# A change to a kernel

A Trainium2 kernel in Tile. Each change is traced through the code before it is run; then its result is given, and at the end why.

## The inputs

From the reference program:

~~~python
D_MODEL = 1024
BATCH = 1
SEQ = 512
DEPTH = 2
GRID_W = 64
CTX_LEN = 256
N_MIXERS = 3
N_HEADS = 16
N_KV_HEADS = 4
HEAD_DIM = 64
Q_PER_KV = N_HEADS // N_KV_HEADS
WINDOW = 128
ATTN_BLOCK = 128
ATTN_SCALE = HEAD_DIM ** -0.5
ROPE_BASE = 10000.0
ROPE_FREQS = HEAD_DIM // 4
CHUNK = 128
GMLP_WIDTH = D_MODEL
GMLP_GROUPS = 8
GMLP_GROUP_DIM = GMLP_WIDTH // GMLP_GROUPS
CONV_WIDTH = 3
N_EXPERTS = 16
N_EXPERT_GROUPS = 4
EXPERTS_PER_GROUP = N_EXPERTS // N_EXPERT_GROUPS
TOP_K = 2
D_EXPERT = 512
MOE_BLOCK = 128
ALPHA = (2 * DEPTH) ** 0.25
BETA = (8 * DEPTH) ** -0.25
LN_EPS = 1e-5
kernel_name = "hybrid_dit_interleaved_moe"
_drawn_inputs = setup_inputs
def setup_inputs(seed: int = 0) -> dict:
    key = jax.random.key(seed)
    keys = jax.random.split(key, 32)
    kgen = (keys[i] for i in range(32))
    D = D_MODEL
    def nrm(shape, scale):
        return jax.random.normal(next(kgen), shape, jnp.float32) * scale
    n_a = len(range(0, DEPTH, N_MIXERS))
    n_b = len(range(1, DEPTH, N_MIXERS))
    n_c = len(range(2, DEPTH, N_MIXERS))
    qkv_width = (N_HEADS + 2 * N_KV_HEADS) * HEAD_DIM
    return {
        "x": nrm((BATCH, SEQ, D), 1.0),
        "c": nrm((BATCH, D), 1.0),
        "ctx": nrm((BATCH, CTX_LEN, D), 1.0),
        "c_ctx": nrm((D,), 1.0),
        "w_mod": nrm((DEPTH, D, 6 * D), 0.5 * D ** -0.5),
        "b_mod": nrm((DEPTH, 6 * D), 0.02),
        "ln1_g": 1.0 + nrm((DEPTH, D), 0.02),
        "ln1_b": nrm((DEPTH, D), 0.02),
        "ln2_g": 1.0 + nrm((DEPTH, D), 0.02),
        "ln2_b": nrm((DEPTH, D), 0.02),
        "router_w": nrm((D, N_EXPERTS), D ** -0.5),
        "router_bias": nrm((N_EXPERTS,), 0.01),
        "moe_w1": nrm((DEPTH, N_EXPERTS, D, D_EXPERT), D ** -0.5),
        "moe_w3": nrm((DEPTH, N_EXPERTS, D, D_EXPERT), D ** -0.5),
        "moe_w2": nrm((DEPTH, N_EXPERTS, D_EXPERT, D), BETA * D_EXPERT ** -0.5),
        "a_w_qkv": nrm((n_a, D, qkv_width), D ** -0.5),
        "a_w_o": nrm((n_a, N_HEADS * HEAD_DIM, D), BETA * (N_HEADS * HEAD_DIM) ** -0.5),
        "a_sink": nrm((n_a, N_HEADS), 0.5),
        "b_w_in": nrm((n_b, D, 2 * GMLP_WIDTH), D ** -0.5),
        "b_b_in": nrm((n_b, 2 * GMLP_WIDTH), 0.02),
        "b_ln_g": 1.0 + nrm((n_b, GMLP_WIDTH), 0.02),
        "b_ln_b": nrm((n_b, GMLP_WIDTH), 0.02),
        "b_w_s": nrm((n_b, GMLP_GROUPS, CHUNK, CHUNK), 0.5 * CHUNK ** -0.5),
        "b_b_s": 1.0 + nrm((n_b, CHUNK, GMLP_GROUPS), 0.02),
        "b_w_out": nrm((n_b, GMLP_WIDTH, D), BETA * GMLP_WIDTH ** -0.5),
        "c_w_in": nrm((n_c, D, 3 * D), D ** -0.5),
        "c_w_conv": nrm((n_c, CONV_WIDTH, D), CONV_WIDTH ** -0.5),
        "c_w_out": nrm((n_c, D, D), BETA * D ** -0.5),
    }
def setup_inputs(seed=0):
    import zlib
    import numpy as np
    out = dict(_drawn_inputs(seed))
    spreads = {}
    factors = {'ctx': 5.907,
     'b_mod': 3.123,
     'a_sink': 64.0,
     'b_b_in': 8.0,
     'b_ln_g': 64.0,
     'b_ln_b': 64.0,
     'b_b_s': 38.935,
     'router_bias': 2.708}
    for name, (base, spread) in spreads.items():
        noise = np.random.default_rng([zlib.crc32(name.encode()), seed]).standard_normal(out[name].shape)
        drawn = base * np.exp(spread * noise) if base else spread * noise
        out[name] = jnp.asarray(drawn.astype(out[name].dtype))
    for name, factor in factors.items():
        out[name] = (out[name] * factor).astype(out[name].dtype)
    return out
~~~

## The kernel

This version passes the check below. Parts that the changes do not touch are left out, as marked.

~~~python
import math
from contextlib import ExitStack
import concourse.bass as bass
import concourse.tile as tile
from concourse import mybir
from concourse._compat import with_exitstack
F32 = mybir.dt.float32
F32R = mybir.dt.float32r
BF = mybir.dt.bfloat16
I32 = mybir.dt.int32
AF = mybir.ActivationFunctionType
OP = mybir.AluOpType
AX = mybir.AxisListType
ALPHA = 4.0 ** 0.25
EPS = 1e-5
D = 1024
T = 512
NT = 4
# ... lines 19 to 24 stand in the diff
def make_consts():
    import numpy as np
    a = np.zeros((128, C_END), np.float32)
    i = np.arange(128)
    a[:, C_ID:C_ID + 128] = np.eye(128)
    a[:, C_MP:C_MP + 128] = np.where(i[None, :] < i[:, None], NEG, 0.0)
# ... lines 31 to 48 left out
    a[:, C_MISC] = i
    a[:, C_MISC + 1:C_MISC + 5] = j[None, :]
    return a
@with_exitstack
def hybrid_kernel(ctx: ExitStack, tc: tile.TileContext, A, out, dbg=None, stop=None):
    nc = tc.nc
# ... lines 55 to 61 stand in the diff
    dr = ctx.enter_context(tc.tile_pool(name="dr", bufs=1, space=bass.MemoryType.DRAM))
    pass
    uid = [0]
    def nid():
        uid[0] += 1
        return uid[0]
    def slot(shape, dt=F32, nm="s"):
        return S.tile(shape, dt, name=f"{nm}{nid()}", tag="s")
    def xslot(shape, dt=F32, nm="x"):
        return XP.tile(shape, dt, name=f"{nm}{nid()}", tag="x")
    def psA():
        return ps.tile([128, 1024], F32, name=f"pa{nid()}", tag="A", bufs=2)
    def psB():
        return ps.tile([128, 512], F32, name=f"pb{nid()}", tag="B", bufs=2)
    def psT(dt=F32):
        return ps.tile([128, 512], dt, name=f"pt{nid()}", tag="T", bufs=2)
# ... lines 78 to 84 stand in the diff
    pieces += [("xT", j) for j in range(4)]
    pieces += [("qkv", j) for j in range(4, 12)]
    pieces += [("mod", 0, j) for j in range(16, 48)]
    pieces += [("mod", 1, j) for j in range(48)]
    pieces += [("wo", j) for j in range(8)]
# ... lines 90 to 100 left out
    pos = {p: i for i, p in enumerate(pieces)}
# ... lines 102 to 104 left out
    LS, LR = [4], [8]
    limit = [pos["moe", 0, E - 1, 11] + 1]
    def issue(n):
        while issued[0] < min(n, limit[0]):
            p = pieces[issued[0]]
            src = A[p[0]]
            for q in p[1:]:
                src = src[q]
            t = slot([128, 1024], F32, "raw")
            SP.dma_start(t, src)
            raws[p] = t
            issued[0] += 1
    def split(src):
        hi = slot([128, 1024], F32R, "wh")
        lo = slot([128, 1024], F32R, "wl")
        SC.copy(hi, src)
        V.tensor_sub(lo, src, hi.bitcast(F32))
        return hi, lo
# ... lines 123 to 133 left out
    def raw(*p):
        i = pos[p]
        used.add(i)
        issue(i + 1)
        return raws[p]
    def hl(*p):
        ensure_split(pos[p] + 1)
        return pairs[p]
    def adv(*p):
        i = pos[p]
        issue(i + 1 + LR[0])
        ensure_split(i + 1 + LS[0])
        issue(i + 1 + LS[0] + LR[0])
    cc = cst.tile([128, C_END], F32, name="cc")
# ... lines 148 to 154 stand in the diff
    rb = cst.tile([128, 16], F32, name="rb")
    SC.dma_start(rb, A["rbias"].to_broadcast([128, 16]))
    rw = cst.tile([128, 8, 16], F32, name="rw")
# ... lines 158 to 163 stand in the diff
    SC.activation(cs[:, :, 16:32], cvec[:, 8:16, None].to_broadcast([128, 8, 16]), AF.Silu)
    sel2 = cst.tile([128, 2], F32R, name="sel2")
    V.tensor_copy(sel2[:, 0:1], cc[:, C_SEL:C_SEL + 1])
    V.tensor_copy(sel2[:, 1:2], cc[:, C_SELX:C_SELX + 1])
    idr = cst.tile([128, 128], F32R, name="idr")
    V.tensor_copy(idr, idf)
# ... lines 170 to 173 left out
    iotab = cst.tile([128, 128], BF, name="iotab")
    V.tensor_copy(iotab, cc[:, C_IOTA:C_IOTA + 128])
    trib = cst.tile([128, 128], BF, name="trib")
    V.tensor_copy(trib, cc[:, C_TRI:C_TRI + 128])
    onesb = cst.tile([128, 128], BF, name="onesb")
    V.memset(onesb, 1.0)
    selr = cst.tile([128, 128], F32R, name="selr")
    V.tensor_copy(selr, cc[:, C_SEL:C_SEL + 128])
    nsink = cst.tile([128, 16], F32, name="nsink")
# ... lines 183 to 190 stand in the diff
        if j % 4 == 0:
            gacc[l] = psB()
        p = gacc[l]
        c0 = (j // 2 % 2) * 256
        for k in range(4):
            PE.matmul(p[32 * k:32 * k + 32, c0:c0 + 256], cs[:, (j % 2) * 4 + k, :], w[:, k * 256:(k + 1) * 256],
                      start=(j % 2 == 0), stop=(j % 2 == 1), skip_group_check=True)
        adv("mod", l, j)
        if j % 4 < 3:
            return
        n = j // 4
        ph = tt2([128, 512], F32R, "gph")
# ... lines 203 to 221 stand in the diff
            SC.dma_start(bm, A["bmod"][l:l + 1, n * 512:(n + 1) * 512])
            r = tt2([1, 512], F32, "gr")
            V.tensor_add(r, q[0:1, :], bm)
            row = l * 4 + (n - 4) // 2
            SC.dma_start(mdr[row:row + 1, (n % 2) * 512:(n % 2) * 512 + 512], r)
    def load_row(ap, nm="row", alloc=slot):
        t = alloc([128, D], F32, nm)
        SC.dma_start(t, ap.to_broadcast([128, D]))
        return t
# ... lines 231 to 248 stand in the diff
        hl("qkv", j)
    for a in range(4):
# ... lines 251 to 257 stand in the diff
        r = slice(i * 128, (i + 1) * 128)
        for j in range(4):
            wh, wl = hl(w, 4 * c + j)
            for kk in range(2):
                k = 2 * j + kk
                hh, hlo = h[k]
                o = slice(kk * 512, kk * 512 + 512)
                PE.matmul(p, hh[:, r], wh[:, o], start=(k == 0), stop=False)
                PE.matmul(p, hh[:, r], wl[:, o], start=False, stop=False)
                PE.matmul(p, hlo[:, r], wh[:, o], start=False, stop=(k == 7))
    def rope(p, t, nh):
        n = nh * 64
        t1 = tt2([128, 512], F32, "rp1")[:, :n]
        t2 = tt2([128, 512], F32, "rp2")[:, :n]
# ... lines 272 to 276 left out
        tv = t2.rearrange("p (h a b i) -> p h a b i", a=2, b=2, i=16)
# ... lines 278 to 305 left out
        V.tensor_tensor(kl, kv_, kh.bitcast(F32), op=OP.subtract)
# ... lines 307 to 319 left out
    LS[0], LR[0] = 4, 5
# ... lines 321 to 324 left out
        for _ in range(n):
# ... lines 326 to 356 left out
    OT = {}
    LR[0] = 6
    def att_unit(t, p, prev):
        lo, hi = max(t - 1, 0), min(t + 2, 4)
# ... lines 361 to 365 left out
        nm = small([128, 8], F32, "nm")
        sums = small([128, 8], F32, "sums")
        pv = att_pv(*prev) if prev else iter(())
        for j in range(8):
# ... lines 370 to 387 left out
            if j % 4 == 3:
                js = slice(j - 3, j + 1)
                es = small([128, 4], F32, "es")
# ... lines 391 to 396 left out
        for _ in pv:
            pass
        return P, list(range(lo, hi)) + [4, 5]
    def att_pv(t, p, P, kbs):
# ... lines 401 to 403 left out
        for i, kb in enumerate(kbs):
            tl = slot([128, 2, 512], F32, "PT")
            for a in range(2):
                pt = psT()
# ... lines 408 to 422 left out
        OT[t, p] = slot([128, 2, 512], F32R, "OT")
# ... lines 424 to 428 left out
            cur = att_unit(t, p, prev)
            prev = (t, p) + cur
            gem(8)
    for _ in att_pv(*prev):
        pass
# ... lines 434 to 440 stand in the diff
        mv = small([128, 2], F32, "mv")
# ... lines 442 to 506 stand in the diff
        si = ss[:, :, :, None].to_broadcast([128, 4, 4, 4])
        V.tensor_tensor(gt, sj, si, op=OP.is_gt)
        V.tensor_tensor(eq, sj, si, op=OP.is_equal)
        V.tensor_tensor(eq, eq, pair[:, None, :, :].to_broadcast([128, 4, 4, 4]), op=OP.mult)
        V.tensor_add(gt, gt, eq)
# ... lines 512 to 520 stand in the diff
        ge = small([128, 4, 4], F32, "rge")
        gj = gs[:, None, :].to_broadcast([128, 4, 4])
        gi = gs[:, :, None].to_broadcast([128, 4, 4])
        V.tensor_tensor(gg, gj, gi, op=OP.is_gt)
        V.tensor_tensor(ge, gj, gi, op=OP.is_equal)
        V.tensor_mul(ge, ge, pair)
        V.tensor_add(gg, gg, ge)
        rg = small([128, 4], F32, "rrg")
# ... lines 529 to 591 stand in the diff
        GP.indirect_dma_start(out=xg, out_offset=None, in_=hdr,
                              in_offset=bass.IndirectOffsetOnAxis(ap=gi, axis=0),
                              bounds_check=T - 1, oob_is_err=False)
        return xg
    def to_xT(xg):
        xt = [slot([128, 8, 128], F32R, "xt") for _ in range(2)]
        for a in range(2):
            pt = psT()
            for k in range(4):
                c = (a * 4 + k) * 128
                PE.transpose(pt[:, k * 128:(k + 1) * 128], xg[:, c:c + 128], idf)
            d = slice(a * 4, a * 4 + 4)
            pv = pt.rearrange("p (k n) -> p k n", k=4)
            SC.copy(xt[0][:, d, :], pv)
            V.tensor_sub(xt[1][:, d, :], pv, xt[0][:, d, :].bitcast(F32))
        return xt
    def gemm1(xt, get, adv):
        p = psA()
        for k in range(8):
            w = get(k)
            for a, b in ((0, 0), (0, 1), (1, 0)):
                for n in range(2):
                    ns = slice(n * 512, n * 512 + 512)
                    PE.matmul(p[:, ns], xt[a][:, k, :], w[b][:, ns], start=(k == 0 and a + b == 0),
                              stop=(k == 7 and a == 1))
            adv(k)
        return p
    def glu(p):
        s = tt2([128, 512], F32, "si")
        SC.activation(s, p[:, :512], AF.Silu)
        V.tensor_mul(s, s, p[:, 512:])
        return s
    def to_hT(s):
        pt = psT()
        for k in range(4):
            PE.transpose(pt[:, k * 128:(k + 1) * 128], s[:, k * 128:(k + 1) * 128], idf)
        hh = tt2([128, 512], F32R, "hh")
        hlo = tt2([128, 512], F32R, "hl")
# ... lines 630 to 637 stand in the diff
            for a, b in ((0, 0), (0, 1), (1, 0)):
                for n in range(2):
# ... lines 640 to 669 stand in the diff
            p = gemm1(xt, lambda j: hl("moe", l, e, j), lambda j: adv("moe", l, e, j))
            s = glu(p)
            if e + 1 < E:
                xt = to_xT(xg)
# ... lines 674 to 679 left out
    def overflow_plan(l):
        R = RT[l]
# ... lines 682 to 686 left out
        V.tensor_scalar(ov, pp, 128.5, None, op0=OP.is_gt)
# ... lines 688 to 694 left out
        V.tensor_reduce(cum, q, axis=AX.X, op=OP.add)
# ... lines 696 to 704 left out
        V.tensor_reduce(jb[:, 0:7], L, axis=AX.X, op=OP.add)
        V.tensor_sub(jb[:, 0:7], iota7, jb[:, 0:7])
        V.tensor_scalar(jb[:, 0:7], jb[:, 0:7], 1.0, -128.0, op0=OP.add, op1=OP.mult)
        ints = small([128, 8], I32, "oint", 1)
        V.tensor_copy(ints[:, 0:7], eb[:, 0:7])
        V.tensor_copy(ints[:, 7:8], cum[:, 15:16])
# ... lines 711 to 738 stand in the diff
            V.tensor_tensor(q, R["key"], e1[:, None, :].to_broadcast([128, 4, 16]), op=OP.mult)
            kb = small([128, 4], F32, "okb", 1)
            V.tensor_reduce(kb, q, axis=AX.X, op=OP.add)
            V.tensor_scalar(kb, kb, R["jb"][:, b:b + 1], None, op0=OP.add)
            ab = small([128, 4, 8], BF, "oab", 1)
            for t in range(4):
                q8 = tt2([128, 8, 16], F32, "oq8")
                V.tensor_tensor(q8, R["aux"][:, t].rearrange("p e c -> p c e"),
                                e1[:, None, :].to_broadcast([128, 8, 16]), op=OP.mult)
# ... lines 748 to 750 left out
            p = psB()
            for t in range(4):
                oh = small([128, 128], BF, "oh", 6)
                V.tensor_scalar(oh, iotab, kb[:, t:t + 1], None, op0=OP.is_equal)
                PE.matmul(p[:, 0:8], oh, ab[:, t, :], start=(t == 0), stop=(t == 3))
# ... lines 756 to 886 stand in the diff
    r = {}
    c = np.ascontiguousarray
    r["x"] = c(g["x"][0].reshape(4, 128, D))
    r["xT"] = c(g["x"][0].T.reshape(4, 2, 128, T).transpose(0, 2, 1, 3).reshape(4, 128, 1024))
    r["cT"] = c(g["ctx"][0].T.reshape(2, 4, 128, 256).transpose(0, 2, 1, 3).reshape(2, 128, 1024))
    r["cvec"] = c(np.concatenate([g["c"][0].reshape(8, 128).T, g["c_ctx"].reshape(8, 128).T], 1))
# ... lines 893 to 899 stand in the diff
    r["rbias"] = c(g["router_bias"].reshape(1, 16))
    r["sink"] = c(g["a_sink"].reshape(1, 16))
    w = g["a_w_qkv"][0].reshape(4, 2, 128, 3, 512)[:, :, :, [2, 0, 1]]
    r["qkv"] = c(w.transpose(3, 0, 2, 1, 4).reshape(12, 128, 1024))
    w = g["a_w_o"][0].reshape(2, 2, 4, 64, 1024).transpose(0, 2, 1, 3, 4).reshape(4, 2, 128, 2, 512)
    r["wo"] = c(w.transpose(3, 0, 2, 1, 4).reshape(8, 128, 1024))
    moe = np.empty((2, E, 12, 128, 1024), np.float32)
# ... lines 907 to 922 left out
def kernel(**inputs):
# ... lines 924 to 927 left out
    A = {k: nc.dram_tensor("in_" + k, a.shape, mybir.dt.from_np(a.dtype), kind="ExternalInput").ap()
# ... lines 929 to 934 left out
~~~

## The check

Each version is built for the chip and then run in the instruction-level simulator with its race detector on. The run must end, and the outputs must be finite and agree with the reference within bounds. A version can fail by a data race, a semaphore race, a deadlock, NaN or inf, wrong values, a read of memory that it has not written, or a refusal by the build. The simulator fills memory that was never written with NaN and refuses most reads of bytes that still belong to an earlier tile. Tile gives a tile its slot at its first write; tiles of one tag take their slots in the order in which the code first writes them, while other ready work may be reordered; a deadlock over slots is found when the kernel is built.

## Change 1, to the kernel above

~~~diff
--- before.py
+++ after.py
@@ -19,6 +19,7 @@
 E = 16
 NEG = -1.0e30
 OOB = 16384.0
+NS = 36
 C_ID, C_MP, C_MN, C_COS, C_SIN, C_IOTA, C_TRI, C_SEL, C_SELX, C_T16, C_PAIR, C_MISC = (
     0, 128, 256, 384, 640, 896, 1024, 1152, 1280, 1408, 1664, 1680)
 C_END = 1712
@@ -55,7 +56,7 @@
     dbg = dbg or {}
     V, SC, PE, GP, SP = nc.vector, nc.scalar, nc.tensor, nc.gpsimd, nc.sync
     cst = ctx.enter_context(tc.tile_pool(name="cst", bufs=1))
-    S = ctx.enter_context(tc.tile_pool(name="s", bufs=36))
+    S = ctx.enter_context(tc.tile_pool(name="s", bufs=NS))
     XP = ctx.enter_context(tc.tile_pool(name="xp", bufs=6))
     sm = ctx.enter_context(tc.tile_pool(name="sm", bufs=1))
     ps = ctx.enter_context(tc.tile_pool(name="ps", bufs=2, space=bass.MemoryType.PSUM))
@@ -78,7 +79,7 @@
     def small(shape, dt=F32, nm="m", bufs=2):
         return sm.tile(shape, dt, name=f"{nm}_{nid()}", tag=nm, bufs=bufs)
     def tt2(shape, dt=F32, nm="t"):
-        return sm.tile(shape, dt, name=f"{nm}_{nid()}", tag="t2", bufs=10)
+        return sm.tile(shape, dt, name=f"{nm}_{nid()}", tag="t2", bufs=9)
     dump = lambda name, ap: SP.dma_start(dbg[name], ap) if name in dbg else None
     pieces = [("mod", 0, j) for j in range(16)]
     pieces += [("cT", 0), ("cT", 1)] + [("qkv", j) for j in range(4)]
@@ -148,7 +149,7 @@
     SC.dma_start(cc, A["consts"])
     cvec = cst.tile([128, 16], F32, name="cvec")
     SC.dma_start(cvec, A["cvec"])
-    bcol = cst.tile([128, 2, 16], F32, name="bcol")
+    bcol = cst.tile([128, 2, 32], F32, name="bcol")
     SC.dma_start(bcol, A["bcol"])
     sinkv = cst.tile([128, 16], F32, name="sinkv")
     SC.dma_start(sinkv, A["sink"].to_broadcast([128, 16]))
@@ -158,6 +159,10 @@
     SC.dma_start(rw, A["rw"])
     binu = cst.tile([128, 8], F32, name="binu")
     SC.dma_start(binu, A["binu"])
+    lncol = cst.tile([128, 2, 4, 8], F32, name="lncol")
+    SC.dma_start(lncol, A["lncol"])
+    onesf = cst.tile([128, 128], F32, name="onesf")
+    GP.memset(onesf, 1.0)
     idf = cc[:, C_ID:C_ID + 128]
     cs = cst.tile([128, 8, 32], F32, name="cs")
     SC.activation(cs[:, :, 0:16], cvec[:, 0:8, None].to_broadcast([128, 8, 16]), AF.Silu)
@@ -183,8 +188,8 @@
     V.tensor_scalar(nsink, sinkv, -1.0, None, op0=OP.mult)
     mdr = dr.tile([8, D], F32, name="mdr")
     hdr = dr.tile([T, D], F32, name="hdr")
-    ydr = dr.tile([2 * T, D], F32, name="ydr")
-    mcol = [cst.tile([128, 16, 2], F32, name=f"mcol{l}") for l in range(2)]
+    zdr = [dr.tile([T, D], F32, name=f"zdr{l}") for l in range(2)]
+    mcol = [cst.tile([128, 32, 2], F32, name=f"mcol{l}") for l in range(2)]
     gacc = {}
     def gemv(l, j):
         w = raw("mod", l, j)
@@ -203,19 +208,21 @@
         pl = tt2([128, 512], F32R, "gpl")
         SC.copy(ph, p)
         V.tensor_sub(pl, p, ph.bitcast(F32))
-        q = psT()
-        if n < 4:
+        if n in (0, 1, 2, 3, 6, 7, 8, 9):
+            q = psT()
             for c in range(4):
                 PE.matmul(q[:, 2 * c:2 * c + 2], ph[:, c * 128:(c + 1) * 128], sel2, start=(c == 0), stop=False,
                           skip_group_check=True)
                 PE.matmul(q[:, 2 * c:2 * c + 2], pl[:, c * 128:(c + 1) * 128], sel2, start=False, stop=True,
                           skip_group_check=True)
-            m = mcol[l][:, n * 4:n * 4 + 4, :]
+            c0 = (n if n < 4 else n - 2) * 4
+            m = mcol[l][:, c0:c0 + 4, :]
             V.tensor_tensor(m, q[:, 0:8].rearrange("p (c t) -> p c t", t=2),
-                            bcol[:, l, n * 4:n * 4 + 4, None].to_broadcast([128, 4, 2]), op=OP.add)
-            if n >= 2:
+                            bcol[:, l, c0:c0 + 4, None].to_broadcast([128, 4, 2]), op=OP.add)
+            if n in (2, 3, 8, 9):
                 V.tensor_scalar(m, m, 1.0, None, op0=OP.add)
-        else:
+        if n >= 4:
+            q = psT()
             PE.matmul(q, selr, ph, start=True, stop=False)
             PE.matmul(q, selr, pl, start=False, stop=True)
             bm = tt2([1, 512], F32, "gb")
@@ -231,18 +238,19 @@
     LS[0], LR[0] = 4, 14
     for j in range(16):
         gemv(0, j)
-    dump("mcol", mcol[0].rearrange("p a b -> p (a b)"))
-    def hsplit(src, hi, lo, l, k, col, n):
+    dump("mcol", mcol[0][:, 0:16].rearrange("p a b -> p (a b)"))
+    def hsplit(src, hi, lo, k, col, n):
+        g, b = mcol[0][:, 8 + k, col:col + 1], mcol[0][:, k, col:col + 1]
         tmp = tt2([128, 512], F32, "ht")[:, :n]
-        V.tensor_scalar(tmp, src, mcol[l][:, 8 + k, col:col + 1], mcol[l][:, k, col:col + 1], op0=OP.mult, op1=OP.add)
-        SC.activation(hi, src, AF.Identity, bias=mcol[l][:, k, col:col + 1], scale=mcol[l][:, 8 + k, col:col + 1])
+        V.tensor_scalar(tmp, src, g, b, op0=OP.mult, op1=OP.add)
+        SC.activation(hi, src, AF.Identity, bias=b, scale=g)
         V.tensor_sub(lo, tmp, hi.bitcast(F32))
     cT, hT = {}, {}
     for a in range(2):
         cr = raw("cT", a)
         hi, lo = slot([128, 4, 256], F32R, "cTh"), slot([128, 4, 256], F32R, "cTl")
         for k in range(4):
-            hsplit(cr[:, k * 256:(k + 1) * 256], hi[:, k, :], lo[:, k, :], 0, a * 4 + k, 1, 256)
+            hsplit(cr[:, k * 256:(k + 1) * 256], hi[:, k, :], lo[:, k, :], a * 4 + k, 1, 256)
             cT[a * 4 + k] = (hi[:, k, :], lo[:, k, :])
         adv("cT", a)
     for j in range(4):
@@ -251,7 +259,7 @@
         xr = raw("xT", a)
         hi, lo = slot([128, 2, 512], F32R, "hTh"), slot([128, 2, 512], F32R, "hTl")
         for k in range(2):
-            hsplit(xr[:, k * 512:(k + 1) * 512], hi[:, k, :], lo[:, k, :], 0, a * 2 + k, 0, 512)
+            hsplit(xr[:, k * 512:(k + 1) * 512], hi[:, k, :], lo[:, k, :], a * 2 + k, 0, 512)
             hT[a * 2 + k] = (hi[:, k, :], lo[:, k, :])
         issue(pos["xT", a] + 1 + LR[0])
     def proj(p, h, i, w, c):
@@ -434,7 +442,7 @@
     gem(96)
     [dump(f"OT{t}{p}", OT[t, p].bitcast(F32).rearrange("p b c -> p (b c)")) for t in range(4) for p in range(2)]
     if stop == "attn": return
-    def ln_hat(z, dst):
+    def ln_stats(z):
         st = small([128, 2, 6], F32, "st")
         for i in range(2):
             V.bn_stats(st[:, i, :], z[:, i * 512:(i + 1) * 512])
@@ -442,65 +450,94 @@
         V.bn_aggr(mv, st)
         v = small([128, 1], F32, "nv")
         V.tensor_scalar(v, mv[:, 1:2], EPS, None, op0=OP.add)
-        sh = small([128, 1], I32, "nsh")
-        V.tensor_scalar(sh, v.bitcast(I32), 1, None, op0=OP.arith_shift_right)
         y = small([128, 1], F32, "ny")
-        V.tensor_scalar(y.bitcast(I32), sh, -1, 0x5F3759DF, op0=OP.mult, op1=OP.add)
+        yi = y.bitcast(I32)
+        V.tensor_scalar(yi, v.bitcast(I32), 1, None, op0=OP.arith_shift_right)
+        V.tensor_scalar(yi, yi, -1, 0x5F3759DF, op0=OP.mult, op1=OP.add)
         u = small([128, 1], F32, "nu")
-        for _ in range(4):
+        for _ in range(3):
             V.scalar_tensor_tensor(u, y, v, y, op0=OP.mult, op1=OP.mult)
             V.tensor_scalar(u, u, -0.5, 1.5, op0=OP.mult, op1=OP.add)
             V.tensor_mul(y, y, u)
         nmr = small([128, 1], F32, "nmr")
         V.scalar_tensor_tensor(nmr, mv[:, 0:1], -1.0, y, op0=OP.mult, op1=OP.mult)
-        SC.activation(dst, z, AF.Identity, bias=nmr, scale=y)
-    X = [xslot([128, D], F32, "x") for _ in range(4)]
-    for t in range(4):
-        SC.dma_start(X[t], A["x"][t])
+        return y, nmr
     RT = {}
     def ln1_rows(l):
         ga = load_row(mdr[l * 4:l * 4 + 1, :])
-        shf = load_row(mdr[l * 4 + 1:l * 4 + 2, :])
-        scf = load_row(mdr[l * 4 + 2:l * 4 + 3, :])
+        G = load_row(mdr[l * 4 + 2:l * 4 + 3, :])
+        B = load_row(mdr[l * 4 + 1:l * 4 + 2, :])
         g1 = load_row(A["ln1_g"][l:l + 1, :])
         b1 = load_row(A["ln1_b"][l:l + 1, :])
-        G = slot([128, D], F32, "row")
-        V.scalar_tensor_tensor(G, scf, 1.0, g1, op0=OP.add, op1=OP.mult)
-        V.scalar_tensor_tensor(scf, scf, 1.0, b1, op0=OP.add, op1=OP.mult)
-        V.tensor_add(scf, scf, shf)
-        return ga, g1, b1, G, scf
-    def out_proj(name, n, lh, z, ga, t):
+        t = slot([128, D], F32, "row")
+        GP.tensor_mul(t, G, b1)
+        GP.tensor_add(B, B, t)
+        GP.tensor_add(B, B, b1)
+        V.scalar_tensor_tensor(G, G, 1.0, g1, op0=OP.add, op1=OP.mult)
+        SC.mul(g1, g1, ALPHA)
+        SC.mul(b1, b1, ALPHA)
+        gc = small([128, 8], F32, "gc", 1)
+        bc = small([128, 8], F32, "bc", 1)
+        V.tensor_mul(gc, mcol[l][:, 24:32, 0], lncol[:, l, 0, :])
+        V.tensor_mul(bc, mcol[l][:, 24:32, 0], lncol[:, l, 1, :])
+        V.tensor_add(bc, bc, mcol[l][:, 16:24, 0])
+        rwg = small([128, 8, 16], F32, "rwg", 1)
+        V.tensor_tensor(rwg, rw, gc[:, :, None].to_broadcast([128, 8, 16]), op=OP.mult)
+        p = psT()
+        for k in range(8):
+            PE.matmul(p[:, 0:16], onesf, rwg[:, k, :], start=(k == 0), stop=(k == 7))
+        q = psT()
+        for k in range(8):
+            PE.matmul(q[:, 0:16], bc[:, k:k + 1].to_broadcast([128, 128]), rw[:, k, :], start=(k == 0), stop=(k == 7))
+        R = {}
+        R["rwg"] = rwg
+        R["se"] = small([128, 16], F32, "Rse", 1)
+        R["be"] = small([128, 16], F32, "Rbe", 1)
+        V.tensor_copy(R["se"], p[:, 0:16])
+        V.tensor_copy(R["be"], q[:, 0:16])
+        R["sel"] = small([128, 4, 16], BF, "Rsel", 1)
+        R["aux"] = small([128, 4, 16, 8], BF, "Raux", 1)
+        R["key"] = small([128, 4, 16], F32, "Rkey", 1)
+        R["gi"] = small([128, 16], I32, "Rgi", 1)
+        R["g"] = small([128, 16], F32, "Rg", 1)
+        GP.tensor_copy(R["aux"][:, :, :, 0], cc[:, C_MISC:C_MISC + 1, None].to_broadcast([128, 4, 16]))
+        GP.tensor_copy(R["aux"][:, :, :, 1], cc[:, C_MISC + 1:C_MISC + 5, None].to_broadcast([128, 4, 16]))
+        GP.memset(R["aux"][:, :, :, 2], 1.0)
+        GP.memset(R["aux"][:, :, :, 6:8], 0.0)
+        RT[l] = R
+        return ga, g1, b1, G, B
+    def out_half(name, n, lh, z, x, ga, t):
         p = psB()
         for j in range(4):
             wh, wl = hl(name, 4 * n + j)
-            for cc_ in range(2):
-                c = j * 2 + cc_
-                o = slice(cc_ * 512, cc_ * 512 + 512)
+            for i in range(2):
+                c = j * 2 + i
+                o = slice(i * 512, i * 512 + 512)
                 PE.matmul(p, lh(t, c, 0), wh[:, o], start=(c == 0), stop=False)
                 PE.matmul(p, lh(t, c, 0), wl[:, o], start=False, stop=False)
                 PE.matmul(p, lh(t, c, 1), wh[:, o], start=False, stop=(c == 7))
         ns = slice(n * 512, n * 512 + 512)
-        tmp = tt2([128, 512], F32, "op")
-        V.tensor_mul(tmp, p, ga[:, ns])
-        V.scalar_tensor_tensor(z[:, ns], X[t][:, ns], ALPHA, tmp, op0=OP.mult, op1=OP.add)
-    def route(l, t, h):
+        V.tensor_mul(z[:, ns], p, ga[:, ns])
+        V.scalar_tensor_tensor(z[:, ns], x[:, ns], ALPHA, z[:, ns], op0=OP.mult, op1=OP.add)
+    def logits(l, z, n, lg):
+        pt = psT()
+        for k in range(4):
+            PE.transpose(pt[:, k * 128:(k + 1) * 128], z[:, n * 512 + k * 128:n * 512 + (k + 1) * 128], idf)
+        zt = tt2([128, 512], F32, "zt")
+        SC.copy(zt, pt)
+        for k in range(4):
+            PE.matmul(lg, zt[:, k * 128:(k + 1) * 128], RT[l]["rwg"][:, n * 4 + k, :], start=(n + k == 0),
+                      stop=(n + k == 4), skip_group_check=True)
+    def route(l, t, lg, rstd, nmr):
         R = RT[l]
-        ht = []
-        for a in range(2):
-            pt = psT()
-            for k in range(4):
-                PE.transpose(pt[:, k * 128:(k + 1) * 128], h[:, (a * 4 + k) * 128:(a * 4 + k + 1) * 128], idf)
-            x_ = tt2([128, 512], F32, "rh")
-            (SC.copy if a == 0 else V.tensor_copy)(x_, pt)
-            ht.append(x_)
-        lg = psB()[:, :16]
-        for k in range(8):
-            PE.matmul(lg, ht[k // 4][:, (k % 4) * 128:(k % 4 + 1) * 128], rw[:, k, :], start=(k == 0), stop=(k == 7))
+        pair = cc[:, C_PAIR:C_PAIR + 16].rearrange("p (a b) -> p a b", a=4)
+        u = small([128, 16], F32, "ru")
+        V.scalar_tensor_tensor(u, R["se"], nmr, R["be"], op0=OP.mult, op1=OP.add)
+        V.scalar_tensor_tensor(u, lg, rstd, u, op0=OP.mult, op1=OP.add)
         s = small([128, 16], F32, "rs")
-        SC.activation(s, lg, AF.Sigmoid)
+        SC.activation(s, u, AF.Sigmoid)
         ss = small([128, 4, 4], F32, "rss")
         V.tensor_add(ss.rearrange("p a b -> p (a b)"), s, rb)
-        pair = cc[:, C_PAIR:C_PAIR + 16].rearrange("p (a b) -> p a b", a=4)
         gt = small([128, 4, 4, 4], F32, "rgt")
         eq = small([128, 4, 4, 4], F32, "req")
         sj = ss[:, :, None, :].to_broadcast([128, 4, 4, 4])
@@ -512,9 +549,8 @@
         rank = small([128, 4, 4], F32, "rrk")
         V.tensor_reduce(rank, gt, axis=AX.X, op=OP.add)
         sel = small([128, 4, 4], F32, "rse")
-        V.tensor_scalar(sel, rank, 1.5, None, op0=OP.is_lt)
         w2 = small([128, 4, 4], F32, "rw2")
-        V.tensor_mul(w2, ss, sel)
+        V.scalar_tensor_tensor(w2, rank, 1.5, ss, op0=OP.is_lt, op1=OP.mult)
         gs = small([128, 4], F32, "rgs")
         V.tensor_reduce(gs, w2, axis=AX.X, op=OP.add)
         gg = small([128, 4, 4], F32, "rgg")
@@ -529,63 +565,45 @@
         V.tensor_reduce(rg, gg, axis=AX.X, op=OP.add)
         win = small([128, 4], F32, "rwn")
         V.tensor_scalar(win, rg, 0.5, None, op0=OP.is_lt)
-        V.tensor_tensor(sel, sel, win[:, :, None].to_broadcast([128, 4, 4]), op=OP.mult)
+        V.scalar_tensor_tensor(sel, rank, 1.5, win[:, :, None].to_broadcast([128, 4, 4]), op0=OP.is_lt, op1=OP.mult)
         sel16 = sel.rearrange("p a b -> p (a b)")
         V.tensor_copy(R["sel"][:, t, :], sel16)
         pp = psB()[:, :16]
         PE.matmul(pp, trib, R["sel"][:, t, :], start=True, stop=(t == 0))
         for a in range(t):
             PE.matmul(pp, onesb, R["sel"][:, a, :], start=False, stop=(a == t - 1))
-        V.tensor_mul(R["aux"][:, t, :, 2], rank.rearrange("p a b -> p (a b)"), sel16)
         g = small([128, 16], F32, "rg")
-        V.tensor_mul(g, s, sel16)
         den = small([128, 1], F32, "rdn")
-        V.tensor_reduce(den, g, axis=AX.X, op=OP.add)
+        V.scalar_tensor_tensor(g, s, 1.0, sel16, op0=OP.mult, op1=OP.mult, accum_out=den)
         V.reciprocal(den, den)
         V.tensor_scalar(g, g, den, None, op0=OP.mult)
         for i in range(3):
-            V.tensor_copy(R["aux"][:, t, :, 4 + i], g)
+            V.tensor_copy(R["aux"][:, t, :, 3 + i], g)
             if i < 2:
-                V.tensor_sub(g, g, R["aux"][:, t, :, 4 + i])
+                V.tensor_sub(g, g, R["aux"][:, t, :, 3 + i])
         V.scalar_tensor_tensor(R["key"][:, t, :], pp, 1.0, sel16, op0=OP.add, op1=OP.mult)
         V.tensor_scalar(R["key"][:, t, :], R["key"][:, t, :], -1.0, None, op0=OP.add)
-    def route_init(l):
-        R = {}
-        R["sel"] = small([128, 4, 16], BF, "Rsel", 1)
-        R["aux"] = small([128, 4, 16, 8], BF, "Raux", 1)
-        R["key"] = small([128, 4, 16], F32, "Rkey", 1)
-        R["gi"] = small([128, 16], I32, "Rgi", 1)
-        R["si"] = small([128, 16], I32, "Rsi", 1)
-        R["g"] = small([128, 16], F32, "Rg", 1)
-        V.tensor_copy(R["aux"][:, :, :, 0], cc[:, C_MISC:C_MISC + 1, None].to_broadcast([128, 4, 16]))
-        V.tensor_copy(R["aux"][:, :, :, 1], cc[:, C_MISC + 1:C_MISC + 5, None].to_broadcast([128, 4, 16]))
-        V.memset(R["aux"][:, :, :, 3], 1.0)
-        V.memset(R["aux"][:, :, :, 7], 0.0)
-        RT[l] = R
-    def slot_index(r, n, gi, si, g):
-        ix = small([128, 4], F32, "six")[:, :n]
-        iv = small([128, 4], F32, "siv")[:, :n]
+    def slot_index(r, n, gi, g):
+        ix = small([128, 6], F32, "six")[:, :n]
+        iv = small([128, 6], F32, "siv")[:, :n]
         V.scalar_tensor_tensor(ix, r[:, :, 1], 128.0, r[:, :, 0], op0=OP.mult, op1=OP.add)
-        V.tensor_scalar(iv, r[:, :, 3], -OOB, OOB, op0=OP.mult, op1=OP.add)
-        V.tensor_add(ix, ix, iv)
-        V.tensor_copy(gi, ix)
-        V.scalar_tensor_tensor(si, r[:, :, 2], 512.0, ix, op0=OP.mult, op1=OP.add)
-        V.tensor_add(g, r[:, :, 4], r[:, :, 5])
-        V.tensor_add(g, g, r[:, :, 6])
-    def slots4(l, a):
+        V.tensor_scalar(iv, r[:, :, 2], -OOB, OOB, op0=OP.mult, op1=OP.add)
+        V.tensor_add(gi, ix, iv)
+        V.tensor_add(g, r[:, :, 3], r[:, :, 4])
+        V.tensor_add(g, g, r[:, :, 5])
+    def slots(l, e0, e1):
         R = RT[l]
+        n = e1 - e0
         p = psB()
-        for i in range(4):
-            e = a * 4 + i
+        for i in range(n):
             for t in range(4):
                 oh = small([128, 128], BF, "oh", 6)
-                V.tensor_scalar(oh, iotab, R["key"][:, t, e:e + 1], None, op0=OP.is_equal)
-                PE.matmul(p[:, i * 8:i * 8 + 8], oh, R["aux"][:, t, e, :], start=(i == 0 and t == 0), stop=(t == 3),
-                          skip_group_check=True)
-        r = small([128, 4, 8], F32, "sr")
-        V.tensor_copy(r.rearrange("p a b -> p (a b)"), p[:, :32])
-        es = slice(a * 4, a * 4 + 4)
-        slot_index(r, 4, R["gi"][:, es], R["si"][:, es], R["g"][:, es])
+                V.tensor_scalar(oh, iotab, R["key"][:, t, e0 + i:e0 + i + 1], None, op0=OP.is_equal)
+                PE.matmul(p[:, i * 8:i * 8 + 8], oh, R["aux"][:, t, e0 + i, :], start=(i == 0 and t == 0),
+                          stop=(t == 3), skip_group_check=True)
+        r = small([128, 6, 8], F32, "sr")[:, :n]
+        V.tensor_copy(r.rearrange("p a b -> p (a b)"), p[:, :n * 8])
+        slot_index(r, n, R["gi"][:, e0:e1], R["g"][:, e0:e1])
     def gather(gi):
         xg = slot([128, D], F32, "xg")
         GP.memset(xg, 0.0)
@@ -630,8 +648,14 @@
         SC.copy(hh, pt)
         V.tensor_sub(hlo, pt, hh.bitcast(F32))
         return hh, hlo
-    scat = {}
-    def gemm2(l, ht, get, adv, g, si, gf):
+    def scatter(l, py, g, gi, gf):
+        ys = slot([128, D], F32, "ys")
+        for n in range(2):
+            ns = slice(n * 512, n * 512 + 512)
+            V.scalar_tensor_tensor(ys[:, ns], py[n], g, gf[:, ns], op0=OP.mult, op1=OP.mult)
+        GP.indirect_dma_start(out=zdr[l], out_offset=bass.IndirectOffsetOnAxis(ap=gi, axis=0), in_=ys,
+                              in_offset=None, bounds_check=T - 1, oob_is_err=False, compute_op=OP.add)
+    def gemm2(ht, get, adv):
         py = [psB(), psB()]
         for k in range(4):
             w = get(8 + k)
@@ -640,30 +664,23 @@
                     PE.matmul(py[n], ht[a][:, k * 128:(k + 1) * 128], w[b][:, n * 512:n * 512 + 512],
                               start=(k == 0 and a + b == 0), stop=(k == 3 and a == 1))
             adv(8 + k)
-        ys = slot([128, D], F32, "ys")
-        for n in range(2):
-            ns = slice(n * 512, n * 512 + 512)
-            V.scalar_tensor_tensor(ys[:, ns], py[n], g, gf[:, ns], op0=OP.mult, op1=OP.mult)
-        st = GP.indirect_dma_start(out=ydr, out_offset=bass.IndirectOffsetOnAxis(ap=si, axis=0), in_=ys,
-                                   in_offset=None, bounds_check=2 * T - 1, oob_is_err=False)
-        for o in scat.setdefault(l, []):
-            tc.declare_no_dep(st.ins, o.ins, reason="disjoint rows")
-        scat[l].append(st)
+        return py
     def moe(l):
         R = RT[l]
         gf = load_row(mdr[l * 4 + 3:l * 4 + 4, :], alloc=xslot)
-        slots4(l, 0)
+        slots(l, 0, 1)
         xg = gather(R["gi"][:, 0:1])
+        slots(l, 1, 4)
         for a in range(1, 4):
-            slots4(l, a)
+            slots(l, 4 * a, 4 * a + 4)
         xt = to_xT(xg)
         overflow_plan(l)
         pend = None
         LS[0], LR[0] = 6, 8
         def fin():
             e, ht = pend
-            gemm2(l, ht, lambda j: hl("moe", l, e, j), lambda j: adv("moe", l, e, j), R["g"][:, e:e + 1],
-                  R["si"][:, e:e + 1], gf)
+            py = gemm2(ht, lambda j: hl("moe", l, e, j), lambda j: adv("moe", l, e, j))
+            scatter(l, py, R["g"][:, e:e + 1], R["gi"][:, e:e + 1], gf)
         for e in range(E):
             if e + 1 < E:
                 xg = gather(R["gi"][:, e + 1:e + 2])
@@ -711,28 +728,16 @@
         R["eb"], R["jb"], R["int"] = eb, jb, ints
     def overflow(l, gf):
         R = RT[l]
-        why = "counts of experts' blocks, bounded by the number of tokens"
+        why = "blocks past the first of an expert: their count and experts are bounded by the number of tokens"
         n = nc.values_load(R["int"][0:1, 7:8], min_val=0, max_val=7, skip_runtime_bounds_check_because=why)
-        def block(b):
+        wr = {}
+        def fetch(b):
             ew = nc.values_load(R["int"][0:1, b:b + 1], engines=[mybir.EngineType.SP], min_val=0, max_val=E - 1,
                                 skip_runtime_bounds_check_because=why)
-            wr, wp, ni, nsp = {}, {}, [0], [0]
-            def fetch(j):
-                while ni[0] < min(j, 12):
-                    wr[ni[0]] = slot([128, 1024], F32, "raw")
-                    SP.dma_start(wr[ni[0]], A["moe"][l, bass.ds(ew, 1), ni[0]].rearrange("a p n -> (a p) n"))
-                    ni[0] += 1
-            def get(j):
-                fetch(j + 1)
-                while nsp[0] <= j:
-                    wp[nsp[0]] = split(wr[nsp[0]])
-                    nsp[0] += 1
-                return wp[j]
-            def adv_(j):
-                fetch(j + 7)
-                if j + 3 < 12:
-                    get(j + 3)
-            fetch(6)
+            for j in range(12):
+                wr[b, j] = slot([128, 1024], F32, "raw")
+                SP.dma_start(wr[b, j], A["moe"][l, bass.ds(ew, 1), j].rearrange("a p n -> (a p) n"), cond=n > b)
+        def block(b):
             e1 = small([128, 16], F32, "oe1", 1)
             V.tensor_scalar(e1, cc[:, C_IOTA:C_IOTA + 16], R["eb"][:, b:b + 1], None, op0=OP.is_equal)
             q = tt2([128, 4, 16], F32, "obq")
@@ -756,131 +761,164 @@
             r = small([128, 1, 8], F32, "osr", 1)
             V.tensor_copy(r.rearrange("p a b -> p (a b)"), p[:, :8])
             gi = small([128, 1], I32, "ogi", 1)
-            si = small([128, 1], I32, "osi", 1)
             g = small([128, 1], F32, "og", 1)
-            slot_index(r, 1, gi, si, g)
-            xt = to_xT(gather(gi))
-            ht = to_hT(glu(gemm1(xt, get, adv_)))
-            gemm2(l, ht, get, adv_, g, si, gf)
-        def nest(b):
+            slot_index(r, 1, gi, g)
+            xg = gather(gi)
+            xt = slot([128, 8, 128], F32, "xt")
+            for a in range(2):
+                pt = psT()
+                for k in range(4):
+                    c = (a * 4 + k) * 128
+                    PE.transpose(pt[:, k * 128:(k + 1) * 128], xg[:, c:c + 128], idf)
+                (SC.copy if a else V.tensor_copy)(xt[:, a * 4:a * 4 + 4, :], pt.rearrange("p (k n) -> p k n", k=4))
+            p = psA()
+            for k in range(8):
+                for i in range(2):
+                    ns = slice(i * 512, i * 512 + 512)
+                    PE.matmul(p[:, ns], xt[:, k, :], wr[b, k][:, ns], start=(k == 0), stop=(k == 7))
+            s = glu(p)
+            pt = psT()
+            for k in range(4):
+                PE.transpose(pt[:, k * 128:(k + 1) * 128], s[:, k * 128:(k + 1) * 128], idf)
+            ht = tt2([128, 512], F32, "hh")
+            SC.copy(ht, pt)
+            py = [psB(), psB()]
+            for k in range(4):
+                for i in range(2):
+                    PE.matmul(py[i], ht[:, k * 128:(k + 1) * 128], wr[b, 8 + k][:, i * 512:i * 512 + 512],
+                              start=(k == 0), stop=(k == 3))
+            scatter(l, py, g, gi, gf)
+        fetch(0)
+        for b in range(7):
+            if b < 6:
+                fetch(b + 1)
             with tc.If(n > b):
                 block(b)
-                if b < 6:
-                    nest(b + 1)
-        nest(0)
-    def combine(l):
-        g2 = load_row(A["ln2_g"][l:l + 1, :])
-        b2 = load_row(A["ln2_b"][l:l + 1, :])
+    def mix_out(l, name, X, lh):
+        ga, g1, b1, G, B = ln1_rows(l)
+        for j in range(8):
+            hl(name, j)
+        LS[0], LR[0] = 0, 3
+        adv(name, 7)
         for t in range(4):
-            yt = [slot([128, D], F32, "yt") for _ in range(2)]
-            for i in range(2):
-                SP.dma_start(yt[i], ydr[i * T + t * 128:i * T + (t + 1) * 128, :])
-            z = yt[0]
-            V.tensor_add(z, z, yt[1])
-            V.scalar_tensor_tensor(z, X[t], ALPHA, z, op0=OP.mult, op1=OP.add)
-            ln_hat(z, z)
-            V.tensor_mul(z, z, g2)
-            V.tensor_add(X[t], z, b2)
-            if l == 1:
-                SP.dma_start(out[0, t * 128:(t + 1) * 128, :], X[t])
-    def mix_out(l, name, lh):
-        ga, g1, b1, G, B = ln1_rows(l)
-        route_init(l)
-        zz = []
-        LS[0], LR[0] = 4, 4
-        rt = []
-        for n in range(2):
-            for t in range(4):
-                if n == 0:
-                    zz.append(slot([128, D], F32, "z"))
-                z = zz[t]
-                out_proj(name, n, lh, z, ga, t)
-                if n == 0 and t == 0:
-                    adv(name, 3)
-                if n == 1 and t == 3:
-                    adv(name, 7)
-                if rt:
-                    rt.pop()()
-                if n:
-                    ln_hat(z, z)
-                    h = slot([128, D], F32, "h")
-                    V.tensor_mul(h, z, G)
-                    V.tensor_add(h, h, B)
-                    SP.dma_start(hdr[t * 128:(t + 1) * 128, :], h)
-                    GP.tensor_mul(z, z, g1)
-                    GP.tensor_add(X[t], z, b1)
-                    rt.append(lambda t=t, h=h: route(l, t, h))
-        rt.pop()()
-    mix_out(0, "wo", lambda t, c, s: OT[t, c // 4][:, s, (c % 4) * 128:(c % 4 + 1) * 128])
-    [dump(f"x1_{t}", X[t]) for t in range(4)]
+            z = xslot([128, D], F32, "z")
+            lg = psB()[:, :16]
+            for n in range(2):
+                out_half(name, n, lh, z, X[t], ga, t)
+            for n in range(2):
+                logits(l, z, n, lg)
+            rstd, nmr = ln_stats(z)
+            route(l, t, lg, rstd, nmr)
+            SC.activation(z, z, AF.Identity, bias=nmr, scale=rstd)
+            h = slot([128, D], F32, "h")
+            V.tensor_mul(h, z, G)
+            V.tensor_add(h, h, B)
+            SC.dma_start(hdr[t * 128:(t + 1) * 128, :], h)
+            GP.tensor_mul(z, z, g1)
+            GP.tensor_add(z, z, b1)
+            GP.dma_start(zdr[l][t * 128:(t + 1) * 128, :], z)
+            dump(f"x{2 * l + 1}_{t}", z)
+    X = [xslot([128, D], F32, "x") for _ in range(4)]
+    for t in range(4):
+        SC.dma_start(X[t], A["x"][t])
+    mix_out(0, "wo", X, lambda t, c, s: OT[t, c // 4][:, s, (c % 4) * 128:(c % 4 + 1) * 128])
     if stop == "mix0": return
     moe(0)
-    combine(0)
-    [dump(f"x2_{t}", X[t]) for t in range(4)]
-    if stop == "layer0": return
-    LS[0], LR[0] = 4, 6
-    gT = {}
-    for k in range(8):
-        if k % 2 == 0:
-            hi, lo = slot([128, 2, 512], F32R, "gh"), slot([128, 2, 512], F32R, "gl")
-        pt = psT()
-        for t in range(4):
-            PE.transpose(pt[:, t * 128:(t + 1) * 128], X[t][:, k * 128:(k + 1) * 128], idf)
-        hsplit(pt, hi[:, k % 2, :], lo[:, k % 2, :], 1, k, 0, 512)
-        gT[k] = (hi[:, k % 2, :], lo[:, k % 2, :])
+    g2 = load_row(A["ln2_g"][0:1, :])
+    b2 = load_row(A["ln2_b"][0:1, :])
     binv = load_row(A["binv"])
     lng = load_row(A["blng"])
     lnb = load_row(A["blnb"])
-    vv = [slot([128, D], F32, "v") for _ in range(4)]
-    for n in range(2):
-        ns = slice(n * 512, n * 512 + 512)
-        for t in range(4):
+    gc = small([128, 8], F32, "gc2", 1)
+    bc = small([128, 8], F32, "bc2", 1)
+    V.tensor_mul(gc, mcol[1][:, 8:16, 0], lncol[:, 0, 2, :])
+    V.tensor_mul(bc, mcol[1][:, 8:16, 0], lncol[:, 0, 3, :])
+    V.tensor_add(bc, bc, mcol[1][:, 0:8, 0])
+    gT = [(slot([128, 2, 512], F32R, "gh"), slot([128, 2, 512], F32R, "gl")) for _ in range(4)]
+    X = []
+    vv = []
+    gk = {k: (gT[k // 2][0][:, k % 2, :], gT[k // 2][1][:, k % 2, :]) for k in range(8)}
+    LS[0], LR[0] = 0, 6
+    issue(pos["winv", 7] + 1)
+    for t in range(4):
+        x = xslot([128, D], F32, "x")
+        SP.dma_start(x, zdr[0][t * 128:(t + 1) * 128, :])
+        rstd, nmr = ln_stats(x)
+        SC.activation(x, x, AF.Identity, bias=nmr, scale=rstd)
+        ts = slice(t * 128, (t + 1) * 128)
+        for a in range(2):
+            pt = psT()
+            for k in range(4):
+                c = (a * 4 + k) * 128
+                PE.transpose(pt[:, k * 128:(k + 1) * 128], x[:, c:c + 128], idf)
+            tmp = tt2([128, 512], F32, "ht")
+            for k in range(4):
+                kk = a * 4 + k
+                V.tensor_scalar(tmp[:, k * 128:(k + 1) * 128], pt[:, k * 128:(k + 1) * 128], gc[:, kk:kk + 1],
+                                bc[:, kk:kk + 1], op0=OP.mult, op1=OP.add)
+            for b in range(2):
+                hi, lo = gT[a * 2 + b]
+                tv = tmp[:, b * 256:(b + 1) * 256].rearrange("p (k n) -> p k n", k=2)
+                SC.copy(hi[:, :, ts], tv)
+                V.tensor_sub(lo[:, :, ts], tv, hi[:, :, ts].bitcast(F32))
+        GP.tensor_mul(x, x, g2)
+        GP.tensor_add(x, x, b2)
+        dump(f"x2_{t}", x)
+        X.append(x)
+        v = slot([128, D], F32, "v")
+        for n in range(2):
             p = psB()
-            proj(p, gT, t, "winv", n)
-            if t == 0:
-                adv("winv", 4 * n + 3)
-            v = vv[t]
+            proj(p, gk, t, "winv", n)
+            ns = slice(n * 512, n * 512 + 512)
             V.tensor_add(v[:, ns], p, binv[:, ns])
-            SC.activation(v[:, ns], v[:, ns], AF.Gelu_apprx_tanh)
-            if n:
-                ln_hat(v, v)
-                V.tensor_mul(v, v, lng)
-                V.tensor_add(v, v, lnb)
+        SC.activation(v, v, AF.Gelu_apprx_tanh)
+        rstd, nmr = ln_stats(v)
+        SC.activation(v, v, AF.Identity, bias=nmr, scale=rstd)
+        V.tensor_mul(v, v, lng)
+        V.tensor_add(v, v, lnb)
+        vv.append(v)
+    if stop == "layer0": return
     bsr = load_row(A["bs"])
-    uT = []
+    wsr = raw("ws")
+    LS[0], LR[0] = 2, 4
+    gated = []
     for f in range(8):
         wh, wl = hl("winu", f)
         p = psB()
         for k in range(8):
             ws = slice(k * 128, k * 128 + 128)
-            PE.matmul(p, wh[:, ws], gT[k][0], start=(k == 0), stop=False)
-            PE.matmul(p, wh[:, ws], gT[k][1], start=False, stop=False)
-            PE.matmul(p, wl[:, ws], gT[k][0], start=False, stop=(k == 7))
+            PE.matmul(p, wh[:, ws], gk[k][0], start=(k == 0), stop=False)
+            PE.matmul(p, wh[:, ws], gk[k][1], start=False, stop=False)
+            PE.matmul(p, wl[:, ws], gk[k][0], start=False, stop=(k == 7))
         adv("winu", f)
-        if f % 2 == 0:
-            uT.append(slot([128, 2, 512], F32, "uT"))
-        SC.activation(uT[f // 2][:, f % 2, :], p, AF.Gelu_apprx_tanh, bias=binu[:, f:f + 1])
-    wsr = raw("ws")
-    adv("ws")
-    gated = []
-    for g in range(8):
-        p = psB()
+        uT = tt2([128, 512], F32, "uT")
+        SC.activation(uT, p, AF.Gelu_apprx_tanh, bias=binu[:, f:f + 1])
+        p = psT()
         for t in range(4):
-            PE.matmul(p[:, t * 128:(t + 1) * 128], vv[t][:, g * 128:(g + 1) * 128],
-                      wsr[:, g * 128:(g + 1) * 128], start=(t == 0), stop=(t == 3), skip_group_check=True)
+            PE.matmul(p[:, t * 128:(t + 1) * 128], vv[t][:, f * 128:(f + 1) * 128],
+                      wsr[:, f * 128:(f + 1) * 128], start=(t == 0), stop=(t == 3), skip_group_check=True)
         tm = tt2([128, 512], F32, "sg")
         V.tensor_tensor(tm.rearrange("p (t n) -> p t n", t=4), p.rearrange("p (t n) -> p t n", t=4),
-                        bsr[:, None, g * 128:(g + 1) * 128].to_broadcast([128, 4, 128]), op=OP.add)
-        V.tensor_mul(tm, tm, uT[g // 2][:, g % 2, :])
+                        bsr[:, None, f * 128:(f + 1) * 128].to_broadcast([128, 4, 128]), op=OP.add)
+        V.tensor_mul(tm, tm, uT)
         gp = slot([128, 2, 512], F32R, "gp")
         SC.copy(gp[:, 0, :], tm)
         V.tensor_sub(gp[:, 1, :], tm, gp[:, 0, :].bitcast(F32))
         gated.append(gp)
-    mix_out(1, "wout", lambda t, c, s: gated[c][:, s, t * 128:(t + 1) * 128])
-    [dump(f"x3_{t}", X[t]) for t in range(4)]
+    mix_out(1, "wout", X, lambda t, c, s: gated[c][:, s, t * 128:(t + 1) * 128])
     if stop == "mix1": return
     moe(1)
-    combine(1)
+    g2 = load_row(A["ln2_g"][1:2, :])
+    b2 = load_row(A["ln2_b"][1:2, :])
+    for t in range(4):
+        x = slot([128, D], F32, "o")
+        SP.dma_start(x, zdr[1][t * 128:(t + 1) * 128, :])
+        rstd, nmr = ln_stats(x)
+        SC.activation(x, x, AF.Identity, bias=nmr, scale=rstd)
+        eng = GP if t < 2 else V
+        eng.tensor_mul(x, x, g2)
+        eng.tensor_add(x, x, b2)
+        SP.dma_start(out[0, t * 128:(t + 1) * 128, :], x)
 def host_arrays(inputs):
     import numpy as np
     g = {k: np.asarray(v) for k, v in inputs.items() if not k.startswith("c_w_")}
@@ -893,7 +931,9 @@
     w = g["w_mod"].reshape(2, 2, 4, 128, 24, 256).transpose(0, 4, 1, 3, 2, 5)
     r["mod"] = c(w.reshape(2, 48, 128, 1024))
     r["bmod"] = c(g["b_mod"])
-    r["bcol"] = c(g["b_mod"][:, :2048].reshape(2, 16, 128).transpose(2, 0, 1))
+    r["bcol"] = c(g["b_mod"].reshape(2, 6, 8, 128)[:, [0, 1, 3, 4]].reshape(2, 32, 128).transpose(2, 0, 1))
+    ln = np.stack([g["ln1_g"], g["ln1_b"], g["ln2_g"], g["ln2_b"]], 1)
+    r["lncol"] = c(ln.reshape(2, 4, 8, 128).transpose(3, 0, 1, 2))
     for n in ("ln1_g", "ln1_b", "ln2_g", "ln2_b"):
         r[n] = c(g[n])
     r["rw"] = c(g["router_w"].reshape(8, 128, 16).transpose(1, 0, 2))
~~~

### Trace

1. Hunks in order.
- NS names the 36 slots of pool S. Tag t2 drops from 10 to 9 buffers.
- bcol widens to 32 columns. lncol and onesf are new constants.
- ydr is replaced by zdr, one DRAM tile per layer. mcol widens to 32 columns.
- gemv writes columns for n = 0-3 and 6-9, and rows for n >= 4. hsplit loses l.
- ln_hat becomes ln_stats, with three Newton steps.
- ln1_rows folds router weights and holds the routing tiles. out_half and logits are new; route works on raw z.
- aux loses its rank column. slot_index loses si. slots takes a range.
- Scatter becomes an accumulating DMA into zdr.
- Overflow fetches 12 weight slots per block with `cond=n > b` and multiplies in fp32.
- mix_out, the layer 1 mixer and the last norm are rewritten. Host arrays bcol and lncol follow.

2. Does SBUF still fit? Bytes per partition, padded to 32.
- cst gains bcol 128, mcol 256, lncol 256, onesf 512: 1152.
- sm gains gc, bc, gc2, bc2 128; rwg 512; Rse and Rbe 128; ru 128; sr 128. It loses Rsi 64, nsh 64, osi 32. Net 864; six and siv stay at 32.
- t2 gives back 2048.
- The balance is 1152 + 864 - 2048 = -32, so a layout that fitted still fits.
- PSUM tags are unchanged: A 4 banks, B 2, T 2.

3. Do the mod columns agree?
- `c0 = (n if n < 4 else n - 2) * 4` gives 16, 20, 24, 28 for n = 6..9. The host picks chunks `[0, 1, 3, 4]`, so 16-23 is the second shift and 24-31 the second scale, with 1 added for n = 8, 9.
- Rows `(n - 4) // 2` stay gate, shift, scale, gate.
- For n = 6 the second `q = psT()` can wait for the first, but its reader is a V instruction earlier in code, which needs no later PE work. No cycle.
- `gem(96)` stands before mix_out, and every reader of columns 16-31 follows it.

4. Is the folded router the same function?
- B becomes shift + scale*b1 + b1; G becomes (scale+1)*g1. Only afterwards does `SC.mul(g1, g1, ALPHA)` overwrite g1, and Tile orders that write after the reads.
- h = (z*rstd+nmr)*G+B, so logits = rstd*(z·rwg) + nmr*sum(rwg) + bc·rw. The code has `R["se"], nmr, R["be"]`, then `lg, rstd, u`. It matches.
- onesf is 128 by 128, so the sums reach every partition. The broadcast bc column does the same as a stationary operand; it is fp32 in SBUF with element step 0 in the free dimension.
- start is true only at n = k = 0; stop only at n + k = 4, which needs n = 1, k = 3. Transposes between go to T banks, so no `first_mm` clears the lg bits; the Trainium skill's PSUM page limits that clearing to the output's own bank and quadrants.
- lg is created early but first written after both out_half tiles, so B sees p0, p1, lg, pp with two slots. pp's matmul needs sel, by which time lg has been read.

5. Newton: three steps from about 3.4 percent give about 1.7e-3, 5e-6, then fp32 rounding. `yi` in place keeps the same two integer operations.

6. Routing pieces.
- `scalar_tensor_tensor(w2, rank, 1.5, ss, is_lt, mult)` equals the old product; sel likewise with win.
- `accum_out=den` should carry the row sum of s*sel16. If the accumulator followed op1 = mult instead, den would be 0 and its reciprocal inf. The Trainium skill describes the accumulator for reductions without naming this builder's rule, so a small doubt remains.
- Channels 0-5 are index, block, 1, and three gate parts; 6:8 are zeroed. An empty slot gives ix 0, iv 16384, which the bounds check drops. The gi add is exact below 2^24.
- slots(0,1), (1,4), then fours cover columns 0-15. `r[:, :n]` is contiguous, so the flattening holds.

7. Are the accumulating scatters ordered? The DMA page of the Trainium skill warns that an accumulate reads and later writes with nothing holding the bytes, and that duplicate rows within one DMA lose addends. Within one expert block each token appears once, and dropped rows do not write. Between DMAs the earlier no-dependency declarations are gone, so Tile orders each scatter into zdr[l] after the last, and after each `GP.dma_start(zdr[l]...)`. The issuing engine is GpSimd, the one allowed to accumulate. zdr starts as ALPHA*x1, since g1 and b1 are scaled. The two zdr tiles are named apart, like mcol, which already needs both alive.

8. Do the 36 slots deadlock in mix_out(0)?
- Live: OT 8, pairs 16, rows 5, three raws after `adv(name, 7)` with LR 3: 32. Then h, one per t, each freed by its DMA: at most 36.
- While splitting, t has gone and each raw frees after its two parts are made, so demand stays lower.
- XP: X 4, z0, z1 fill 6; z2 waits for X[0], whose last reader is out_half at t = 0. gf follows likewise.

9. Slots in the layer 1 mixer.
- Rows 5, gT 8, raws 8 is 21. The four n = 0 splits leave 5+8+4+8 = 25, v0 26, all splits 30, v3 33, bsr 34.
- `raw("ws")` may issue winu raws too, if winu precedes ws (the list is left out). They wait for winv pairs, freed by PE work earlier in code.
- winu f = 4, with ws after winu: 14 fixed, 5 gated, 6 pairs, about 4 raws: near 30. f = 7: 14+8+4+4 = 30.
- mix_out(1): 8+16+5+3 = 32 plus h. No cycle.
- t2 with 9: glu and pending ht hold about 5; each mixer pass holds two or three. Attention's use is left out.

10. Layer 1 values: gc = (1+scale)*ln2_g and bc adds shift, using lncol[:, 0, 2] and [:, 0, 3]. `gT[a * 2 + b]` holds k = 4a+2b and the next, which is gk's mapping. At each t proj reads only columns just written.

11. Overflow.
- fetch(0) and fetch(1) take 24 slots; xg, xt, ys make 27. fetch(2) waits for block 0's readers, earlier in code.
- Can wr be read unwritten? Reads sit under `tc.If(n > b)`, the DMA under the same condition; they agree.
- Can ew exceed 15 for b >= n? It is now loaded unconditionally. The lines that form eb are left out. Where n <= b the DMA is off, so the address should not be used. This stays open, with the printed condition as protection.
- fp32 shapes: xt[:, k, :] is 128 by 128, and 512 columns fill one bank.
- The raised limit before `issue(pos["winv", 7] + 1)` lies in unprinted lines; the old code needed the same raise to load winv.

12. Weighing. No certain fault was met. Ranked doubts: the switched-off fetch with a possibly large ew, then the accumulator operation, then unseen t2 use. The riskiest new access is the accumulating write of zdr, closed by `compute_op=OP.add` on one tracked tile without the former no-dependency declaration. The forecast is a pass.

Verdict before the run: it passes the check (chance of passing: 73 in 100).

### Result

The version passed the check.

## Why change 1 passed

A near version deadlocked:

~~~text
DeadlockException: Deadlock detected!
Tile h2333_9579 (needed by I-9580, InstTensorTensor from kernel.py::814) is waiting for a slot of tag 's' of pool 's' (bufs=36); all of that tag's slots are held by gp2209_9028, gp2216_9070, gp2223_9112, gp2231_9156, gp2239_9200, gp2247_9244, gp2253_9284, gp2261_9328, raw2297_9420, raw2298_9422, raw2299_9424, raw2300_9426, raw2301_9428, raw2302_9430, row2262_9331, row2263_9333, row2264_9335, row2265_9337, row2266_9339, wh2255_9312, wh2280_9386, wh2282_9390, wh2284_9394, wh2286_9398, wh2289_9404, wh2292_9410, wh2295_9416, wl2256_9313, wl2281_9387, wl2283_9391, wl2285_9395, wl2287_9399, wl2290_9 [cut]
[cut]
~~~

From that version to this one:

~~~diff
--- before.py
+++ after.py
@@ -799,8 +799,8 @@
         for j in range(8):
             hl(name, j)
-        LS[0], LR[0] = 0, 6
+        LS[0], LR[0] = 0, 3
         adv(name, 7)
         for t in range(4):
-            z = slot([128, D], F32, "z")
+            z = xslot([128, D], F32, "z")
             lg = psB()[:, :16]
             for n in range(2):
~~~

The rule, from the message and the code: a tag's 36 slots must cover `h` and everything that cannot be freed before `h` is first written, or the build stops. The tightest place is `mix_out(1, ...)`. All eight `gated` tiles stay live there, since each `t` slices every one of them. In layer 0, `OT[0, p]` has had its last reader once `t = 0` is projected, so two slots return before the first `h`.

The near version's message names 8 gp, 6 raw, 5 row, 8 wh and 6 wl tiles, 33 in all; the list is then cut. The remaining three are likely the other two wl tiles and `z`. That gives 8+6+5+16+1 = 36. `h` waits on an `InstTensorTensor`, which fits `V.tensor_mul(h, z, G)`. The gp, wh and wl tiles are needed for `t = 1` onward, whose `z`, there a tile of the same tag, is first written after `h` and so waits behind it; `z` of `t = 0` is released only after work that feeds or follows `h`, and the raws, fetched with `LS[0]` at 0, are split only later, into tiles of that tag too. Nothing can be freed.

Here `LR[0]` is 3 and `z = xslot(...)` takes a slot of pool xp, so the count is 8+16+5+3 = 32 before `h`. XP holds four `X` and two `z`; the third `z` takes the slot of `X[0]` after `out_half`. Either line alone would leave room for one `h` by this count: 35 with only `z` moved, 33 with only `LR[0]` lowered (not run).

On a chip. No chip run of this version is shown, and a pass in the simulator leaves that open.

The trace in hindsight. The forecast was right. Steps 8 and 9 decided it: "8+16+5+3 = 32 plus h" is the count that the near version broke. Step 8's "at most 36" is a loose bound, as it does not use the release of `OT[0, p]`. Step 12 named the accumulating write as riskiest, while the tight resource was the slots. For the simulator the pass settles the doubts over `accum_out`, `cond=n > b` and t2 with 9 buffers. Step 9's piece order and t2 use, and step 11's limit and `eb`, rested on left-out lines. No second fault was named.

To carry over. When a change alters prefetch depth or adds a tile to a shared tag, count at each first write every tile whose last reader comes later in the code, prefetched tiles included, and count each layer separately when its operands are released at different points.
